# Gated neighborhood attention and Fourier token mixing with normalized output projection

A Trainium2 kernel in Tile, and a series of changes to it. Each change is traced through the code, then its result is given.

The kernel normalizes 256 prompt and 2048 sample tokens, projects them, runs a neighborhood attention branch and a Fourier mixing branch, gates both, and projects the result back with a residual. Tokens are held in `hH` and `hL` as high and low parts, and `mm3` adds three matmuls into PSUM for each product it forms. Weight and token tiles of the early phases share tag `g` of pool `gp`, which has `NG` slots, while intermediates pass through DRAM tiles such as `vD`, `uD` and `ZD`. TensorE keeps program order throughout, and in the opening Activation, DVE, Pool and SP keep it until `man.close()`. Data dependencies between engines, and the release of slots, are ordered by the semaphores that Tile generates.

## The inputs

The reference program's inputs, by name, type and shape:

~~~text
x_prompt: float32 [1, 256, 1024]
x_sample: float32 [1, 2048, 1024]
w_in: float32 [1, 1024, 3072]
rpb: float32 [1, 8, 15, 31]
w_fourier: float32 [1, 512, 512]
b_fourier: float32 [1, 512]
g_pre: float32 [1, 1024]
g_na: float32 [1, 512]
g_f: float32 [1, 512]
w_out: float32 [1, 1024, 1024]
g_post: float32 [1, 1024]
~~~

## The kernel

This version passes the check below. Parts that the changes do not touch are left out, as marked.

~~~python
from collections import deque
from contextlib import ExitStack
import numpy as np
import concourse.bacc as bacc
import concourse.bass as bass
import concourse.tile as tile
from concourse import mybir
from concourse.bass_utils import run_bass_kernel_spmd
F32 = mybir.dt.float32
F32R = mybir.dt.float32r
I32 = mybir.dt.int32
AF = mybir.ActivationFunctionType
ALU = mybir.AluOpType
PSUM = bass.MemoryType.PSUM
DRAM = bass.MemoryType.DRAM
TP, TS = 256, 2048
T = TP + TS
D = 1024
KC = 8
NA = 512
EPS = 1e-6
BIG = 1e30
NCOL = 1154
NG = 12
ORDER = [0, 1, 8, 2, 3, 4, 5, 6, 7]
LAG = 2
FS = 3
YS = 0
FN = 5
YB = 3
FR = 8
FR0 = 7
AS = 8
XP = range(3, 14, 2)
AR = 24
WS0 = 1
PB = 2
WB = 2
EB = 3
MEND = 59
SQ = 288
MJ = 0
SJ = 1
LASTN = 3
TD = 6
MAN = {mybir.EngineType.Activation, mybir.EngineType.DVE, mybir.EngineType.Pool, mybir.EngineType.SP}
def constants():
    c = {}
    c["ident"] = np.eye(128, dtype=np.float32)
    n1 = np.arange(128)
    f1 = np.zeros((128, 128))
    for k1 in range(64):
        f1[:, 2 * k1] = np.cos(2 * np.pi * ((k1 * n1) % 128) / 128)
        f1[:, 2 * k1 + 1] = np.sin(2 * np.pi * ((k1 * n1) % 128) / 128) if k1 else (-1.0) ** n1
    c["f1"] = f1.reshape(8, 4, 2, 2, 128).transpose(0, 2, 1, 3, 4).reshape(128, 128)
    nrm = 1.0 / np.sqrt(2048 * 64)
    n2 = np.arange(16)
    d = np.zeros((128, 16, 128))
# ... lines 59 to 86 left out
    c["dnyq"] = dn
    n = np.arange(256)[:, None]
    k = np.arange(129)[None, :]
    ang = 2 * np.pi * ((n * k) % 256) / 256
    f256 = np.concatenate([np.cos(ang), np.sin(ang)], axis=1) / np.sqrt(256 * 64)
    c["f256"] = f256.reshape(4, 2, 32, 258).transpose(0, 2, 1, 3).reshape(128, 2, 258)
    j = np.arange(64)
    a64 = 2 * np.pi * ((j[:, None] * j[None, :]) % 64) / 64
    cs = np.zeros((128, 2, 128))
    for b in range(2):
# ... lines 97 to 101 left out
    for p in range(128):
        cc = 31 - p % 32
        for b in range(2):
# ... lines 105 to 107 left out
            cm[p, b] = np.where((kc >= ws) & (kc < ws + 16), 0.0, BIG)
    c["cmask"] = cm.reshape(128, 80)
    rm = np.zeros((128, 11))
    for p in range(128):
# ... lines 112 to 114 left out
    c["rmask"] = rm
    return {k: np.ascontiguousarray(v.astype(np.float32)) for k, v in c.items()}
def layout(inp):
    a = {}
    x = np.concatenate([inp["x_prompt"].reshape(TP, D), inp["x_sample"].reshape(TS, D)], 0)
    a["xn"] = x
    a["xt"] = x.reshape(9, 4, 2, 32, KC, 128).transpose(0, 2, 5, 4, 1, 3).reshape(18, 128, KC, 128)
    w = inp["w_in"][0].reshape(KC, 128, 6, 512)
    q, k, v, za, u, zf = [w[:, :, i] for i in range(6)]
    a["wv"], a["wu"] = [m.reshape(4, 2, 128, 512).transpose(0, 2, 1, 3) for m in (v, u)]
    a["wz"] = np.stack([m[:, :, h * 128:(h + 1) * 128].transpose(1, 0, 2) for m in (zf, za, k, q) for h in range(4)])
    rpb = inp["rpb"][0]
    rp = np.zeros((4, 8, 12, 79), rpb.dtype)
    for rr in range(4):
        rp[rr, :, :, 24:55] = rpb[:, 3 - rr:15 - rr, :]
    cols = np.arange(32)[:, None] + np.arange(40)[None, :]
    tt = np.stack([rp[:, :, :, cols + s] for s in (8, 0)])
    a["tt"] = tt.reshape(2, 4, 4, 2, 12, 32, 40).transpose(2, 1, 5, 0, 3, 4, 6).reshape(4, 128, 2, 2, 480)
    a["wf"] = inp["w_fourier"][0].reshape(4, 128, 512).transpose(1, 0, 2)
    a["bf"] = inp["b_fourier"][0].reshape(4, 128).T
    a["gpre"] = inp["g_pre"][0].reshape(KC, 128).T
    a["gmix"] = np.concatenate([inp["g_na"][0], inp["g_f"][0]]).reshape(8, 128).T
    a["wo"] = inp["w_out"][0].reshape(2, 4, 128, D)
    a["gpost"] = inp["g_post"][0].reshape(1, D)
    return {k: np.ascontiguousarray(v) for k, v in a.items()}
def pbc(ap, n=128):
    return bass.AP(tensor=ap.tensor, offset=ap.offset, ap=[[0, n]] + [list(d) for d in ap.ap[1:]])
def newton(nc, y, s, t):
    if y.shape[-1] == 1:
        nc.vector.scalar_tensor_tensor(out=t, in0=y, scalar=s, in1=y, op0=ALU.mult, op1=ALU.mult)
    else:
        nc.vector.tensor_tensor(out=t, in0=y, in1=y, op=ALU.mult)
        nc.vector.tensor_tensor(out=t, in0=t, in1=s, op=ALU.mult)
    nc.vector.tensor_scalar(t, t, -0.5, 1.5, ALU.mult, ALU.add)
def rsqrt_act(nc, pool, dst, ssum, n, scale):
    s = pool.tile([128, n], F32, tag="rs", name="rs")
    nc.vector.tensor_scalar(s, ssum, scale, EPS, ALU.mult, ALU.add)
    y = pool.tile([128, n], F32, tag="ry", name="ry")
    nc.scalar.activation(y, s, AF.Sqrt)
    nc.vector.reciprocal(y, y)
    t = pool.tile([128, n], F32, tag="rt", name="rt")
    newton(nc, y, s, t)
    nc.vector.tensor_tensor(out=dst, in0=y, in1=t, op=ALU.mult)
def mm3(nc, out, lh, ll, rh, rl, first, last):
    nc.tensor.matmul(out, lh, rh, start=first, stop=False)
    nc.tensor.matmul(out, lh, rl, start=False, stop=False)
    nc.tensor.matmul(out, ll, rh, start=False, stop=last)
def build(tc, A, O):
    nc = tc.nc
    es = ExitStack()
    es.enter_context(tc.manual_schedule(engines={mybir.EngineType.PE}))
    cst = es.enter_context(tc.tile_pool(name="cst", bufs=1))
    dr = es.enter_context(tc.tile_pool(name="dr", bufs=1, space=DRAM))
    qD = dr.tile([4, 128, T], F32, name="qD")
    kD = dr.tile([4, 128, T], F32, name="kD")
    vD = dr.tile([2, 36, 32, 512], F32, name="vD")
    zD = dr.tile([2, 512, T], F32, name="zD")
    ZD = dr.tile([128, 16, 512], F32, name="ZD")
    uD = dr.tile([TP, 512], F32, name="uD")
    invD = dr.tile([1, T], F32, name="invD")
    sD = dr.tile([1, T], F32, name="sD")
    oD = dr.tile([T, D], F32, name="oD")
    yD = dr.tile([2, 4, 128, T], F32, name="yD")
    woD = dr.tile([2, 2, 4, 128, D], F32, name="woD")
    ident = cst.tile([128, 128], F32, name="ident")
    ones = cst.tile([128, 1], F32, name="ones")
    nc.vector.memset(ones, 1.0)
    gpre = cst.tile([128, KC], F32, name="gpre")
    gpq = cst.tile([128, KC], F32, name="gpq")
    gmix = cst.tile([128, KC], F32, name="gmix")
    bfs = cst.tile([128, 4], F32, name="bfs")
    invt = cst.tile([128, 18], F32, name="invt")
    invu = cst.tile([128, 16], F32, name="invu")
    invf = cst.tile([128, 18], F32, name="invf")
    inva = cst.tile([128, 18], F32, name="inva")
    dnyq = cst.tile([128, 2], F32, name="dnyq")
    cm = cst.tile([128, 2, 40], F32, name="cm")
    rmask = cst.tile([128, 11], F32, name="rmask")
    pf = ExitStack()
    gp = pf.enter_context(tc.tile_pool(name="gp", bufs=NG))
    ph = ExitStack()
    hp = ph.enter_context(tc.tile_pool(name="hp", bufs=1))
    st = ph.enter_context(tc.tile_pool(name="st", bufs=2))
    ps = es.enter_context(tc.tile_pool(name="ps", bufs=3, space=PSUM))
    mmc = [0]
    def mmt(n):
        x = mmc[0] % 5 > 2
        mmc[0] += 1
        return ps.tile([128, n], F32, tag="t" if x else "a", name="mm", bufs=2 if x else 3)
    hH = hp.tile([128, KC, T], F32R, name="hH")
    hL = hp.tile([128, KC, T], F32R, name="hL")
    raw = hp.tile([128, 2, 2, 512], F32, tag="ib", name="raw")
    def gt(shape, dtype, name):
        return gp.tile(shape, dtype, tag="g", name=name)
    def load(shape, src, name):
        t = gt(shape, F32, name)
        nc.sync.dma_start(t, src)
        return t
    def split(raw, shape, g, eng):
        eng.tensor_tensor(out=raw, in0=raw, in1=g.unsqueeze(2).to_broadcast(shape), op=ALU.mult)
        wh = gt(shape, F32R, "wh")
        nc.scalar.copy(wh, raw)
        wl = gt(shape, F32R, "wl")
        nc.vector.tensor_tensor(out=wl, in0=raw, in1=wh.bitcast(F32), op=ALU.subtract)
        return wh, wl
    US = [128, 2, 512]
    def load_w(name, kp):
        nc.sync.dma_start(raw[:, kp % 2], A[name][kp])
    def w_tiles():
        return gt(US, F32R, "wh"), gt(US, F32R, "wl")
    def split_w(w, kp, ks=range(2)):
        wh, wl = w
        for k in ks:
            g = gpre[:, 2 * kp + k:2 * kp + k + 1]
            r = raw[:, kp % 2, k]
            nc.scalar.activation(wh[:, k], r, AF.Copy, scale=g)
            nc.vector.scalar_tensor_tensor(out=wl[:, k], in0=r, scalar=g, in1=wh[:, k].bitcast(F32),
                                           op0=ALU.mult, op1=ALU.subtract)
    def xload(c):
        return load([128, KC, 128], A["xt"][c], "xr")
    man = ExitStack()
    man.enter_context(tc.manual_schedule(engines=MAN))
    warm = cst.tile([128, 1], F32, name="warm")
    nc.scalar.activation(warm, ones, AF.Sqrt)
    nc.sync.dma_start(raw[:, 0, 0], A["wv"][0][:, 0])
    nc.sync.dma_start(gpre, A["gpre"])
    xs = [gt([128, KC, 128], F32, "xr")]
    nc.sync.dma_start(xs[0][:, :4], A["xt"][0][:, :4])
    nc.sync.dma_start(raw[:, 0, 1], A["wv"][0][:, 1])
    nc.sync.dma_start(xs[0][:, 4:], A["xt"][0][:, 4:])
    load_w("wv", 1)
    xs.append(xload(1))
    wv = [w_tiles() for j in range(4)]
    def x_split(c, ks=slice(0, 8)):
        xr = xs[c][:, ks]
        ts = slice(c * 128, c * 128 + 128)
        h, l = hH[:, ks, ts], hL[:, ks, ts]
        nc.scalar.copy(h, xr)
        (nc.gpsimd if c in XP else nc.vector).tensor_tensor(out=l, in0=xr, in1=h.bitcast(F32), op=ALU.subtract)
    def x_square(c):
        xr = xs[c]
        nc.scalar.activation(xr, xr, AF.Square)
        sq = st.tile([128, 128], F32, tag="sq", name="sq", bufs=4)
        nc.vector.tensor_reduce(out=sq, in_=xr.rearrange("p k t -> p t k"), axis=mybir.AxisListType.X, op=ALU.add)
        return sq
    def v_mm(c, kps):
        if c not in vps:
            vps[c] = ps.tile([128, 512], F32, tag="b", name="pv", bufs=2) if c % 7 > 4 else mmt(512)
        ts = slice(c * 128, c * 128 + 128)
        for kp in kps:
            for k in range(2):
                kk = 2 * kp + k
                mm3(nc, vps[c], hH[:, kk, ts], hL[:, kk, ts], wv[kp][0][:, k], wv[kp][1][:, k],
                    kk == 0, kk == KC - 1)
    def v_out(c):
        o = st.tile([128, 512], F32, tag="f", name="vo", bufs=3)
        nc.scalar.activation(o, vps.pop(c), AF.Copy, scale=invt[:, c:c + 1])
        nc.sync.dma_start(vD[c % 2, c // 2 * 4:c // 2 * 4 + 4].rearrange("r c e -> (r c) e"), o)
    def stats(c):
        p = ps.tile([128, 2], F32, tag="c", name="pst", bufs=1)
        for j in range(2):
            nc.tensor.matmul(p[:, j:j + 1], sqs_.pop(c + j), ones, start=True, stop=True)
        rsqrt_act(nc, st, invt[:, c:c + 2], p, 2, 1.0 / D)
    f1 = st.tile([128, 128], F32, name="f1", bufs=1)
    f1h = st.tile([128, 128], F32R, name="f1h", bufs=1)
    f1l = st.tile([128, 128], F32R, name="f1l", bufs=1)
    sqs_, vps = {}, {}
    uw = []
    split_w(wv[0], 0, (0,))
    x_split(0, slice(0, 4))
    split_w(wv[0], 0, (1,))
    x_split(0, slice(4, 8))
    load_w("wv", 2)
    xs.append(xload(2))
    split_w(wv[1], 1)
    x_split(1)
    load_w("wv", 3)
    xs.append(xload(3))
    split_w(wv[2], 2)
    x_split(2)
    split_w(wv[3], 3)
    for c, kps in ((0, (0, 1)), (1, (0, 1)), (0, (2,)), (1, (2,)), (2, (0, 1, 2)), (0, (3,)), (1, (3,)), (2, (3,))):
        v_mm(c, kps)
    sqs_[0] = x_square(0)
    for c in range(18):
        if c + 3 < 18:
            x_split(c + 3)
        if c + 1 < 18:
            sqs_[c + 1] = x_square(c + 1)
        if c + 4 < 18:
            xs.append(xload(c + 4))
        if c > 2:
            v_mm(c, range(4))
# ... lines 308 to 312 left out
        if c == 5:
            for t, n in ((ident, "ident"), (gmix, "gmix"), (bfs, "bf"), (dnyq, "dnyq"), (rmask, "rmask"), (f1, "f1")):
                nc.sync.dma_start(t, A[n])
            nc.sync.dma_start(cm, A["cmask"].rearrange("p (b x) -> p b x", b=2))
        if c == 7:
            nc.vector.tensor_scalar(gpq, gpre, -0.125, None, ALU.mult)
            nc.scalar.copy(f1h, f1)
            nc.vector.tensor_tensor(out=f1l, in0=f1, in1=f1h.bitcast(F32), op=ALU.subtract)
        if c in (11, 12):
            load_w("wu", c - 11)
        if c == 17:
            nc.sync.dma_start(invD.rearrange("o (t p) -> p (o t)", p=128), invt)
            nc.sync.dma_start(invu, invD[0:1, TP:].rearrange("o (p n) -> p (o n)", n=16))
            for j in range(2):
                uw.append(w_tiles())
                split_w(uw[j], j)
                load_w("wu", 2 + j)
    v_out(16)
    v_out(17)
    man.close()
    pend = []
    def u_stage1(n2, uh, ul):
        pz = ps.tile([128, 512], F32, tag="b", name="pz", bufs=2)
        mm3(nc, pz, f1h, f1l, uh, ul, True, True)
        z = st.tile([128, 512], F32, tag="f", name="z", bufs=3)
        nc.vector.tensor_copy(z, pz)
        nc.sync.dma_start(ZD[:, n2, :], z)
    def u_mm(g, p, ks):
        cols = slice(g * 128, g * 128 + 128) if g < 2 else slice(TP + g - 2, T, 16)
        for k in ks:
            wh, wl = uw[k // 2]
            mm3(nc, p, hH[:, k, cols], hL[:, k, cols], wh[:, k % 2, :], wl[:, k % 2, :], k == 0, k == KC - 1)
    def u_out(g, p):
        if pend:
            u_stage1(*pend.pop())
        if g < 2:
            o = st.tile([128, 512], F32, tag="f", name="uo", bufs=3)
            nc.scalar.activation(o, p, AF.Copy, scale=invt[:, g:g + 1])
            nc.sync.dma_start(uD[g * 128:g * 128 + 128, :], o)
            return
        n2 = g - 2
        uh = st.tile([128, 512], F32R, tag="fh", name="uh", bufs=2)
        nc.scalar.activation(uh, p, AF.Copy, scale=invu[:, n2:n2 + 1])
        ul = st.tile([128, 512], F32R, tag="ul", name="ul", bufs=1)
        nc.vector.scalar_tensor_tensor(out=ul, in0=p, scalar=invu[:, n2:n2 + 1], in1=uh.bitcast(F32),
                                       op0=ALU.mult, op1=ALU.subtract)
        pend.append((n2, uh, ul))
    BS = [128, KC, 128]
    uw += [w_tiles() for x in range(2)]
    for gs in (range(4), *((g,) for g in range(4, 14)), range(14, 18)):
        ps_ = [mmt(512) for g in gs]
        for g, p in zip(gs, ps_):
            u_mm(g, p, range(4))
        if gs[0] == 0:
            for x in (2, 3):
                split_w(uw[x], x)
            inv_bc = hp.tile([128, T], F32, tag="ib", name="inv_bc")
            nc.sync.dma_start(inv_bc, pbc(invD[0:1, :]))
        if gs[0] == 14:
            nraw = load(BS, A["wz"][0], "wr")
            nw = split(nraw, BS, gpre, nc.gpsimd)
        for g, p in zip(gs, ps_):
            u_mm(g, p, range(4, 8))
            u_out(g, p)
    CH = [slice(0, 256)] + [slice(TP + 512 * i, TP + 512 * i + 512) for i in range(4)]
    for b in range(16):
        kind, blk = divmod(b, 4)
        wh, wl = nw
        if b < 15:
            nw = split(load(BS, A["wz"][b + 1], "wr"), BS, gpq if b + 1 >= 12 else gpre, nc.gpsimd)
        hf, c = divmod(b // 2, 4)
        if b % 2 == 0:
            wraw = load([128, D], A["wo"][hf, c], "wr")
        else:
            g = gmix[:, hf * 4 + c:hf * 4 + c + 1]
            oh = gt([128, D], F32R, "wh")
            nc.scalar.activation(oh, wraw, AF.Copy, scale=g)
            ol = gt([128, D], F32R, "wl")
            nc.vector.scalar_tensor_tensor(out=ol, in0=wraw, scalar=g, in1=oh.bitcast(F32), op0=ALU.mult,
                                           op1=ALU.subtract)
            nc.sync.dma_start(woD[hf, 0, c], oh.bitcast(F32))
            nc.sync.dma_start(woD[hf, 1, c], ol.bitcast(F32))
        rows = slice(blk * 128, blk * 128 + 128)
        for cs in CH:
            n = cs.stop - cs.start
            p = mmt(512)
            for k in range(KC):
                mm3(nc, p[:, :n], wh[:, k, :], wl[:, k, :], hH[:, k, cs], hL[:, k, cs], k == 0, k == KC - 1)
            if pend:
                u_stage1(*pend.pop())
            f = st.tile([128, 512], F32, tag="f", name="f", bufs=3)
            if kind == 1:
                nc.vector.tensor_tensor(out=f[:, :n], in0=p[:, :n], in1=inv_bc[:, cs], op=ALU.mult)
            elif kind == 3:
                c3 = lambda a: a.rearrange("p (x c) -> p x c", c=32)
                nc.vector.tensor_tensor(out=c3(f[:, :n])[:, :, ::-1], in0=c3(p[:, :n]), in1=c3(inv_bc[:, cs]),
                                        op=ALU.mult)
            else:
                for i in range(2):
                    half = lambda a: a.rearrange("p (a b r c) -> p a b r c", b=2, r=4, c=32)[:, :, i]
                    nc.vector.tensor_tensor(
                        out=f[:, :n].rearrange("p (a r b c) -> p a r b c", r=4, b=2, c=32)[:, :, :, i],
                        in0=half(p[:, :n]), in1=half(inv_bc[:, cs]), op=ALU.mult)
            if kind < 2:
                nc.scalar.activation(f[:, :n], f[:, :n], AF.Silu)
# ... lines 418 to 420 left out
    def load_z(gq):
        r = []
        for j in range(2):
            z = gt([128, 2, 512], F32, "zg")
            for i in range(2):
                g8 = (gq * 4 + 2 * j + i) * 8
                nc.sync.dma_start(z[:, i, :], ZD[g8:g8 + 8].rearrange("o n c -> (o n) c"))
            r += [z[:, 0, :], z[:, 1, :]]
        return r
    def load_d(j):
        return load([128, 8, 128], A["d2"][:, 8 * j:8 * j + 8, :], "d2")
    zgs = [load_z(0)]
    d2 = [load_d(0)]
# ... lines 434 to 436 left out
    kp = es.enter_context(tc.tile_pool(name="kp", bufs=2, side="right"))
    tp = es.enter_context(tc.tile_pool(name="tp", bufs=1, side="right"))
    jl = es.enter_context(tc.tile_pool(name="jl", bufs=3, side="right"))
    pq_ = ExitStack()
    sqp = pq_.enter_context(tc.tile_pool(name="sqp", bufs=1, side="right"))
    sqs = sqp.tile([128, T], F32, name="sqs")
    ab = pf.enter_context(tc.tile_pool(name="ab", bufs=1))
    ptb = [ps.tile([128, 512], F32, tag="t", name="ptb", bufs=2) for i in range(2)]
# ... lines 445 to 447 left out
    sm = pg.enter_context(tc.tile_pool(name="smF", bufs=1))
    f256 = sm.tile([128, 2, 258], F32, name="f256")
    nc.sync.dma_start(f256, A["f256"])
    up = sm.tile([128, 2, 512], F32, name="up")
    nc.sync.dma_start(up, uD.rearrange("(t p) c -> p t c", p=128))
    cs2 = sm.tile([128, 2, 128], F32, name="cs2")
    nc.sync.dma_start(cs2, A["cs"])
    wf = sm.tile([128, 4, 512], F32, name="wf")
    nc.sync.dma_start(wf, A["wf"])
    AB = []
    for c in range(4):
        th = ab.tile([128, 2, NCOL], F32R, name=f"abh{c}")
        tl = ab.tile([128, 2, NCOL], F32R, name=f"abl{c}")
        AB.append((th, tl))
    def split_ps(dh, dl, src):
        nc.scalar.copy(dh, src)
        nc.vector.tensor_tensor(out=dl, in0=src, in1=dh.bitcast(F32), op=ALU.subtract)
    def stage2(gq, zg, c):
        th, tl = AB[c]
        x = (gq * 4 + c) % 3 == 2
        p = ps.tile([128, 4, 128], F32, tag="c" if x else "b", name="pab", bufs=1 if x else 2)
# ... lines 469 to 471 left out
        for m in range(2):
            src = p[:, :, m * 64:m * 64 + 64].rearrange("p g (k l) -> p g k l", l=4)
            v = lambda a: a[:, m, :1024].rearrange("p (k q g l) -> p q g k l", k=16, q=4, g=4)[:, gq]
            split_ps(v(th), v(tl), src)
        if gq == 0:
            p = ps.tile([128, 2], F32, tag="a", name="pny")
            nc.tensor.matmul(p, zg[0][:, c * 128:c * 128 + 128], dnyq, start=True, stop=True)
            split_ps(th[:, :, 1024:1025], tl[:, :, 1024:1025], p.unsqueeze(2))
        if gq == 2:
            p = ps.tile([128, 2, 129], F32, tag="a", name="pup")
            for t in range(2):
                nc.tensor.matmul(p.rearrange("p m n -> p (m n)"), up[:, t, c * 128:c * 128 + 128], f256[:, t, :],
                                 start=t == 0, stop=t == 1)
            split_ps(th[:, :, 1025:1154], tl[:, :, 1025:1154], p)
    PQ = []
    def pq(m):
        th, tl = [], []
        for c in range(4):
            if c % 2 == 0:
                h = gt([128, 2, 512], F32R, "pqh")
                l = gt([128, 2, 512], F32R, "pql")
            p = ps.tile([128, 512], F32, tag="a", name="ppq")
            nc.tensor.matmul(p, cs2[:, m, :], wf[:, c, :], start=True, stop=True)
            split_ps(h[:, c % 2, :], l[:, c % 2, :], p)
            th.append(h[:, c % 2, :])
            tl.append(l[:, c % 2, :])
        PQ.append((th, tl))
# ... lines 499 to 507 left out
    KQ = T // 4
    def load_k(pr):
        kh = kp.tile([128, T], F32R, tag="kh", name="kh")
        kl = kp.tile([128, T], F32R, tag="kl", name="kl")
        return kh, kl
    def fetch_k(kk, pr, x):
        ts = slice(x * (T // 2), (x + 1) * (T // 2))
        nc.sync.dma_start(kk[1][:, ts].bitcast(F32), kD[pr, :, ts])
    def split_k(kk, x):
        ts = slice(x * KQ, (x + 1) * KQ)
        nc.scalar.copy(kk[0][:, ts], kk[1][:, ts].bitcast(F32))
        nc.gpsimd.tensor_tensor(out=kk[1][:, ts], in0=kk[1][:, ts].bitcast(F32), in1=kk[0][:, ts].bitcast(F32),
                                op=ALU.subtract)
    def load_t(pr):
        tt = tp.tile([128, 2, 2, 480], F32, tag="tt", name="tt")
        return tt, [(tt, A["tt"][pr])]
    def mask_t(tt, b, h):
        v = tt[:, b, h].rearrange("p (i x) -> p i x", x=40)
        nc.gpsimd.tensor_tensor(out=v, in0=cm[:, b].unsqueeze(1).to_broadcast([128, 12, 40]), in1=v,
                                op=ALU.subtract)
    def mask_i(ti, tt, b, h):
        nc.gpsimd.tensor_tensor(out=ti[:, b, h].rearrange("p (i x) -> p i x", x=40),
                                in0=tt[:, b, h, :440].rearrange("p (i x) -> p i x", x=40),
                                in1=rmask.unsqueeze(2).to_broadcast([128, 11, 40]), op=ALU.add)
    vmain = {}
    def get_v(pr, key):
        if (pr, key) not in vmain:
            t = jl.tile([128, 2, 128], F32, tag="vm", name="vm", bufs=6)
            blk = key % 9
            nc.sync.dma_start(t, vD[:, 4 * blk:4 * blk + 4, :, pr * 128:pr * 128 + 128]
                              .rearrange("b r c e -> (r c) b e"))
            vmain[pr, key] = t
        return vmain[pr, key]
    def units_of(pr):
        units = []
        for rb in ORDER:
# ... lines 544 to 553 left out
            for b in range(2):
                units.append((g, b))
        return units
    def prep(g):
        rb, pr = g["rb"], g["pr"]
        cs = slice(pr * 128, pr * 128 + 128)
        ts = slice(rb * 256, rb * 256 + 256)
        qh = jl.tile([128, 256], F32R, tag="qh", name="qh", bufs=3)
        ql = jl.tile([128, 256], F32R, tag="ql", name="ql", bufs=3)
# ... lines 563 to 565 left out
        ve = jl.tile([88, 2, 128], F32, tag="ve", name="ve", bufs=3)
# ... lines 567 to 570 left out
        za = jl.tile([128, 256], F32, tag="za", name="za", bufs=3)
        nc.sync.dma_start(za, zD[1, cs, ts])
        g["za"] = za
    def split_q(g):
        qh, ql = g["qh"], g["ql"]
        nc.scalar.copy(qh, ql.bitcast(F32))
        nc.gpsimd.tensor_tensor(out=ql, in0=ql.bitcast(F32), in1=qh.bitcast(F32), op=ALU.subtract)
    U = [units_of(pr) for pr in range(4)]
# ... lines 579 to 584 left out
    tin = tp.tile([128, 2, 2, 440], F32, tag="ti", name="ti")
# ... lines 586 to 595 left out
    sm = pg.enter_context(tc.tile_pool(name="smY", bufs=2))
    sqy = pq_.enter_context(tc.tile_pool(name="sqy", bufs=1, side="right"))
    m0 = sm.tile([128, 1], F32, name="m0", bufs=1)
    y0 = sqy.tile([128, 2, 4, 128], F32, name="y0")
    fn = []
    for e in range(4):
        Y = sqy.tile([128, T], F32, tag="Y", name="Y", bufs=1)
        for ti in (2, 0, 1):
            n = 386 if ti == 2 else 384
            cs = slice(384 * ti, 384 * ti + n)
            p1 = ps.tile([128, 512], F32, tag="a", name="py1")
            p2 = ps.tile([128, 512], F32, tag="b", name="py2", bufs=2)
# ... lines 608 to 612 left out
            t1 = sm.tile([128, 386], F32, tag="t1", name="t1", bufs=3)
            nc.scalar.activation(t1[:, :n], p1[:, :n], AF.Identity, bias=bfs[:, e:e + 1])
            if e == 0 and ti == 2:
                nc.scalar.activation(m0, t1[:, 0:1], AF.Exp, scale=0.0)
            def comb(out, sl, op, view=None):
                a, b = t1[:, sl], p2[:, sl]
                if view is not None:
                    a, b = view(a), view(b)
                nc.vector.tensor_tensor(out=out, in0=a, in1=b, op=op)
# ... lines 622 to 646 left out
            if e == 3 and ti == 2:
                sq = sm.tile([128, SQ], F32, tag="sqf", name="sqf", bufs=2)
# ... lines 649 to 656 left out
            if e == 3 and ti == 1:
                p = ps.tile([128, 18], F32, tag="c", name="pfn", bufs=1)
# ... lines 659 to 663 left out
        for i in range(T // SQ):
# ... lines 665 to 667 left out
            elif e < 3:
                sq = sm.tile([128, SQ], F32, tag="sqf", name="sqf", bufs=2)
# ... lines 670 to 677 left out
    jp = pt.enter_context(tc.tile_pool(name="jp", bufs=2))
    sm = pt.enter_context(tc.tile_pool(name="smA", bufs=2))
    ysq = sm.tile([128, T], F32, name="ysq", bufs=1)
    wo1 = [sm.tile([128, 2, 4, 512], F32R, tag=f"wo{n}", name="wo1", bufs=1) for n in range(2)]
    ox = []
    def ox_alloc():
        n = len(ox)
        ox.append(sm.tile([128, 4, D], F32, tag=f"wo{n}", name="ox", bufs=1))
    def wo_rhs(half, x, c, n):
        return wo1[n][:, x, c] if half else WO[x][:, c, n * 512:n * 512 + 512]
    gpb = sm.tile([128, D], F32, name="gpb", bufs=1)
    def f_norm(j):
        if j == 0:
            fn.append(ps.tile([128, 18], F32, tag="a", name="pfn", bufs=3))
        for t in range(2 + 4 * j, 6 + 4 * j):
            nc.tensor.matmul(fn[0][:, t:t + 1], sqs[:, t * 128:t * 128 + 128], ones, start=True, stop=True)
        if j == 3:
            rsq_ops(invf[:, 2:], fn[0][:, 2:18], 16, 1.0 / 512, None)
# ... lines 696 to 701 left out
    def ys_load(d):
        t, half = d["t"], d["half"]
        ts = slice(t * 128, t * 128 + 128)
        n = 4 if half else 3
        if half and t == 0:
            d["raw"], d["z"] = y0[:, 0], y0[:, 1]
            return
        d["raw"] = sm.tile([128, 4, 128], F32, tag="yr", name="yr")
        nc.sync.dma_start(d["raw"][:, :n], yD[half, :n, :, ts].rearrange("c p t -> p c t"))
        if half:
            d["z"] = sm.tile([128, 4, 128], F32, tag="yz", name="yz", bufs=1)
            nc.sync.dma_start(d["z"], zD[0, :, ts].rearrange("(c p) t -> p c t", p=128))
    def ys_mul(d):
        if d["half"] and d["t"]:
            nc.gpsimd.tensor_tensor(out=d["raw"], in0=d["raw"], in1=d["z"], op=ALU.mult)
    def ys_split(d):
        n = 4 if d["half"] else 3
        h = sm.tile([128, 4, 128], F32R, tag="yh", name="yh")
        l = sm.tile([128, 4, 128], F32R, tag="yl", name="yl")
        d["h"], d["l"] = h, l
        nc.scalar.copy(h[:, :n], d["raw"][:, :n])
        nc.vector.tensor_tensor(out=l[:, :n], in0=d["raw"][:, :n], in1=h[:, :n].bitcast(F32), op=ALU.subtract)
        if "last" in d:
            ys_last(d)
    def ys_last(d):
        h, l, src = d["h"], d["l"], d["last"]
        nc.scalar.copy(h[:, 3], src)
        nc.vector.tensor_tensor(out=l[:, 3], in0=src, in1=h[:, 3].bitcast(F32), op=ALU.subtract)
    def of_load(d):
        t = d["t"]
        d["of"] = ox[0][:, d["j"] % 4]
        nc.sync.dma_start(d["of"], oD[t * 128:t * 128 + 128, :])
    def xt_load(d):
        t = d["t"]
        d["xt"] = ox[1][:, d["j"] % 4]
        nc.sync.dma_start(d["xt"], A["xn"][t * 128:t * 128 + 128, :])
    def f_evac(d, n, p):
        t = d["t"]
        if n == 0:
            d["o"] = sm.tile([128, D], F32, tag="xt", name="ofs")
        o = d["o"]
        ns = slice(n * 512, n * 512 + 512)
        if n:
            nc.scalar.activation(o[:, ns], p, AF.Copy, scale=invf[:, t:t + 1])
            nc.sync.dma_start(oD[t * 128:t * 128 + 128, :], o)
        else:
            nc.vector.tensor_scalar(o[:, ns], p, invf[:, t:t + 1], None, ALU.mult)
    def a_norm(rb):
        p = ps.tile([128, 128], F32, tag="c", name="pna", bufs=1)
        for j in range(2):
            t = 2 * rb + j
            nc.tensor.matmul(p[:, j:j + 1], ysq[:, t * 128:t * 128 + 128], ones, start=True, stop=True)
        rsq_ops(inva[:, 2 * rb:2 * rb + 2], p[:, :2], 2, 1.0 / 512, None)
        dq.append(lambda: normed.add(rb))
    def a_evac(d, n, p):
        t = d["t"]
        tr = slice(t * 128, t * 128 + 128)
        if n == 0:
            d["sa"] = sm.tile([128, 4], F32, tag="sa", name="sa")
# ... lines 761 to 764 left out
        jk = sm.tile([128, 512], F32, tag="jk", name="jk", bufs=1)
# ... lines 766 to 775 left out
    def last_piece(d):
# ... lines 777 to 779 left out
        V = nc.vector
        for q in range(2):
            p = ps.tile([128, 256], F32, tag="a", name="pl", bufs=3)
# ... lines 783 to 792 left out
            jk = sm.tile([128, 512], F32, tag="jk", name="jk", bufs=1)
# ... lines 794 to 799 left out
        r = sm.tile([128, 4], F32, tag="sr", name="sr", bufs=1)
# ... lines 801 to 809 left out
    def a_out(d, x):
        t = d["t"]
        tr = slice(t * 128, t * 128 + 128)
        of, xt, sa = d["of"], d["xt"], d["sa"]
        ns = slice(512 * x, 512 * x + 512)
        nc.vector.scalar_tensor_tensor(out=xt[:, ns], in0=of[:, ns], scalar=sa[:, 3:4], in1=xt[:, ns],
                                       op0=ALU.mult, op1=ALU.add)
        nc.sync.dma_start(O["yo"][tr, ns], xt[:, ns])
        if x:
            del d["open"]
# ... lines 820 to 827 left out
    def dstep(k=2):
        while k and dq:
            dq.popleft()()
            k -= 1
    def rsq_ops(dst, ssum, n, scale, add):
        V = nc.vector
        c = {}
        def half_step(k):
# ... lines 836 to 845 left out
            else:
                o = dst if k == 4 else sm.tile([128, n], F32, tag="dy%d" % n, name="dy")
                V.tensor_tensor(out=o, in0=y, in1=t, op=ALU.mult)
                c["y"] = o
        def sqrt():
            c["t"] = sm.tile([128, n], F32, tag="dt%d" % n, name="dt")
            c["y"] = sm.tile([128, n], F32, tag="di%d" % n, name="dr")
            c["s"] = sm.tile([128, n], F32, tag="ds%d" % n, name="ds")
            if n == 1:
                V.scalar_tensor_tensor(out=c["s"], in0=ssum, scalar=scale, in1=add, op0=ALU.mult, op1=ALU.add)
            else:
                V.tensor_scalar(c["s"], ssum, scale, EPS, ALU.mult, ALU.add)
            nc.scalar.activation(c["y"], c["s"], AF.Sqrt)
# ... lines 859 to 867 left out
        def first():
            c["s"] = sm.tile([128, n], F32, tag="ds%d" % n, name="ds")
            c["i"] = sm.tile([128, n], I32, tag="di%d" % n, name="di")
            c["t"] = sm.tile([128, n], F32, tag="dt%d" % n, name="dt")
            c["y"] = c["i"].bitcast(F32)
            if n == 1:
                V.scalar_tensor_tensor(out=c["s"], in0=ssum, scalar=scale, in1=add, op0=ALU.mult, op1=ALU.add)
            else:
                V.tensor_scalar(c["s"], ssum, scale, EPS, ALU.mult, ALU.add)
# ... lines 877 to 885 left out
    def fill(k):
        while k > 0:
            if not cur:
# ... lines 889 to 910 left out
                cur.append([d, n, 0, ps.tile([128, 512], F32, tag="a" if x else "b", name="po", bufs=3 if x else 2)])
# ... lines 912 to 946 left out
    def scores(u):
# ... lines 948 to 951 left out
        sp = [ps.tile([128, 440], F32, tag="a", name="s", bufs=3) for h in range(2)]
# ... lines 953 to 959 left out
        w = jp.tile([128, 2, 440], F32, tag="w", name="w", bufs=WB)
        m = jp.tile([128, 8], F32, tag="m", name="m", bufs=4)
        for h in range(2):
            tv = TI[u["pr"]][:, b, h, :] if nr == 11 else TT[u["pr"]][:, b, h, g["t0"] * 40:g["t0"] * 40 + n]
            nc.vector.tensor_tensor_reduce(out=w[:, h, :n], in0=sp[h][:, :n], in1=tv, scale=1.0, scalar=3.0e38,
                                           op0=ALU.add, op1=ALU.min, accum_out=m[:, h:h + 1])
            dstep()
            nc.scalar.activation(w[:, h, :n], w[:, h, :n], AF.Exp, bias=m[:, h:h + 1], scale=-1.0,
                                 accum_out=m[:, 2 + h:3 + h])
        u["w"], u["m"] = w, m
    def soft(u):
# ... lines 971 to 974 left out
        e = jp.tile([128, 2, 440], F32, tag="e", name="e", bufs=EB)
        nm = nr * 32
        x0, xe = (0, 32) if u["b"] == 0 else (8, 0)
        for h in range(2):
            w3 = w[:, h, :n].rearrange("p (i x) -> p i x", x=40)
            nc.gpsimd.tensor_scalar(e[:, h, :nm].rearrange("p (i x) -> p i x", x=32), w3[:, :, x0:x0 + 32],
                                    m[:, 4 + h:5 + h], 1.0, ALU.mult, ALU.mult)
            nc.gpsimd.tensor_scalar(e[:, h, nm:n].rearrange("p (i x) -> p i x", x=8), w3[:, :, xe:xe + 8],
                                    m[:, 4 + h:5 + h], 1.0, ALU.mult, ALU.mult)
        u["e"] = e
    def chunks(g):
        nr = g["nr"]
        res = []
        for j, v in enumerate(g["v"]):
            res.append((128 * j, min(128, nr * 32 - 128 * j), v))
        res.append((nr * 32, nr * 8, g["ve"]))
        return res
    def transp(u):
        ch = chunks(u["g"])
        n = len(ch) * 128
        o = jp.tile([128, 2, 512], F32, tag="pt", name="pt", bufs=PB)
        for h in range(2):
            for j, (c0, nk, v) in enumerate(ch):
                nc.tensor.transpose(ptb[h][:nk, j * 128:j * 128 + 128], u["e"][:, h, c0:c0 + nk], ident)
            if h == 0 or (u["pr"] == 3 and u["b"] == 0):
                nc.scalar.copy(o[:, h, :n], ptb[h][:, :n])
            else:
                nc.vector.tensor_copy(o[:, h, :n], ptb[h][:, :n])
            dstep()
        u["pt"] = o
    def pv(u):
        g, b, pr = u["g"], u["b"], u["pr"]
        p = ps.tile([128, 128], F32, tag="c", name="pv", bufs=1)
# ... lines 1008 to 1017 left out
        if b == 0:
            g["y"] = jp.tile([128, 256], F32, tag="y", name="y", bufs=YB)
# ... lines 1020 to 1024 left out
        else:
            sq = jp.tile([128, 4, 32], F32, tag="sqa", name="sqa", bufs=2)
            nc.scalar.activation(sq, p3, AF.Square)
            nc.gpsimd.tensor_tensor(out=r3(ysq[:, ts]), in0=r3(ysq[:, ts]), in1=sq, op=ALU.add)
        if b == 1:
            if pr < 3:
# ... lines 1031 to 1038 left out
    UU = [dict(pr=pr, g=g, b=b) for pr in range(4) for g, b in U[pr]]
    NU = len(UU) // 4
    WO = []
    KK = {0: knext}
    TT, TI = {0: ttn}, {0: tin}
    sq3 = pq_.enter_context(tc.tile_pool(name="sq3", bufs=1, side="right")).tile([128, T], F32, name="sq3")
    for s in range(len(UU) + LAG + 2):
# ... lines 1046 to 1075 left out
        if s == NU:
            nc.sync.dma_start(gpb, pbc(A["gpost"]))
        if s == 3 * NU - 8:
            wp = pt.enter_context(tc.tile_pool(name="wp", bufs=1, side="right"))
            WO.extend(wp.tile([128, 4, D], F32R, name="w0%d" % x) for x in range(2))
# ... lines 1081 to 1091 left out
        if s == YS + 1:
            ys_split(tiles[0])
            rsq_ops(invf[:, :2], fn.pop()[:, :2], 2, 1.0 / 512, None)
        if pr == 0 and FN - 4 <= i < FN - 1:
            ts = slice(TP + (i + 4 - FN) * 683, min(TP + (i + 5 - FN) * 683, T))
# ... lines 1097 to 1120 left out
        if 0 < pr < 4 and i in (1, 2, 3, 4):
            if i == 1:
                TI[pr] = tp.tile([128, 2, 2, 440], F32, tag="ti", name="ti")
# ... lines 1124 to 1135 left out
    es.close()
def kernel(**inputs):
    arrays = {**layout({k: np.asarray(v) for k, v in inputs.items()}), **constants()}
    nc = bacc.Bacc("TRN2", target_bir_lowering=False, num_devices=1, dynamic_dma_scratch_size=1024)
    A = {k: nc.dram_tensor(k, v.shape, mybir.dt.from_np(v.dtype), kind="ExternalInput").ap()
         for k, v in arrays.items()}
    O = {"yo": nc.dram_tensor("yo", (T, D), F32, kind="ExternalOutput").ap()}
    with tile.TileContext(nc) as tc:
        build(tc, A, O)
    r = run_bass_kernel_spmd(nc, [arrays], core_ids=[0])
    y = np.asarray(r.results[0]["yo"])
    return y[:TP].reshape(1, TP, D), y[TP:].reshape(1, TS, D)
~~~

## The check

Each version is built for the chip and then run in the instruction-level simulator with its race detector on. The run must end, and the outputs must be finite and agree with the reference within bounds. A version can fail by a data race (a PSUM bank conflict among them), a semaphore race, a deadlock, NaN or inf, wrong values, a read of memory that it has not written, or a refusal by the build. The simulator fills memory that was never written with NaN and refuses most reads of bytes that still belong to an earlier tile. Tile gives a tile its slot at its first write; tiles of one tag take their slots in the order in which the code first writes them, while other ready work may be reordered; a deadlock over slots is found when the kernel is built.

## Change 1, to the kernel above

~~~diff
--- before.py
+++ after.py
@@ -21,7 +21,7 @@
 EPS = 1e-6
 BIG = 1e30
 NCOL = 1154
-NG = 12
+NG = 11
 ORDER = [0, 1, 8, 2, 3, 4, 5, 6, 7]
 LAG = 2
 FS = 3
@@ -203,7 +203,7 @@
         return ps.tile([128, n], F32, tag="t" if x else "a", name="mm", bufs=2 if x else 3)
     hH = hp.tile([128, KC, T], F32R, name="hH")
     hL = hp.tile([128, KC, T], F32R, name="hL")
-    raw = hp.tile([128, 2, 2, 512], F32, tag="ib", name="raw")
+    inv_bc = hp.tile([128, T], F32, name="inv_bc")
     def gt(shape, dtype, name):
         return gp.tile(shape, dtype, tag="g", name=name)
     def load(shape, src, name):
@@ -219,16 +219,16 @@
         return wh, wl
     US = [128, 2, 512]
     def load_w(name, kp):
-        nc.sync.dma_start(raw[:, kp % 2], A[name][kp])
-    def w_tiles():
-        return gt(US, F32R, "wh"), gt(US, F32R, "wl")
+        wl = gt(US, F32R, "wl")
+        nc.sync.dma_start(wl.bitcast(F32), A[name][kp])
+        return gt(US, F32R, "wh"), wl
     def split_w(w, kp, ks=range(2)):
         wh, wl = w
         for k in ks:
             g = gpre[:, 2 * kp + k:2 * kp + k + 1]
-            r = raw[:, kp % 2, k]
-            nc.scalar.activation(wh[:, k], r, AF.Copy, scale=g)
-            nc.vector.scalar_tensor_tensor(out=wl[:, k], in0=r, scalar=g, in1=wh[:, k].bitcast(F32),
+            raw = wl[:, k].bitcast(F32)
+            nc.scalar.activation(wh[:, k], raw, AF.Copy, scale=g)
+            nc.vector.scalar_tensor_tensor(out=wl[:, k], in0=raw, scalar=g, in1=wh[:, k].bitcast(F32),
                                            op0=ALU.mult, op1=ALU.subtract)
     def xload(c):
         return load([128, KC, 128], A["xt"][c], "xr")
@@ -236,15 +236,17 @@
     man.enter_context(tc.manual_schedule(engines=MAN))
     warm = cst.tile([128, 1], F32, name="warm")
     nc.scalar.activation(warm, ones, AF.Sqrt)
-    nc.sync.dma_start(raw[:, 0, 0], A["wv"][0][:, 0])
+    wl0 = gt(US, F32R, "wl")
+    wv = [(gt(US, F32R, "wh"), wl0)]
+    nc.sync.dma_start(wl0[:, 0].bitcast(F32), A["wv"][0][:, 0])
     nc.sync.dma_start(gpre, A["gpre"])
     xs = [gt([128, KC, 128], F32, "xr")]
     nc.sync.dma_start(xs[0][:, :4], A["xt"][0][:, :4])
-    nc.sync.dma_start(raw[:, 0, 1], A["wv"][0][:, 1])
+    nc.sync.dma_start(wl0[:, 1].bitcast(F32), A["wv"][0][:, 1])
     nc.sync.dma_start(xs[0][:, 4:], A["xt"][0][:, 4:])
-    load_w("wv", 1)
-    xs.append(xload(1))
-    wv = [w_tiles() for j in range(4)]
+    for j in range(1, 4):
+        wv.append(load_w("wv", j))
+        xs.append(xload(j))
     def x_split(c, ks=slice(0, 8)):
         xr = xs[c][:, ks]
         ts = slice(c * 128, c * 128 + 128)
@@ -284,15 +286,10 @@
     x_split(0, slice(0, 4))
     split_w(wv[0], 0, (1,))
     x_split(0, slice(4, 8))
-    load_w("wv", 2)
-    xs.append(xload(2))
-    split_w(wv[1], 1)
-    x_split(1)
-    load_w("wv", 3)
-    xs.append(xload(3))
-    split_w(wv[2], 2)
-    x_split(2)
-    split_w(wv[3], 3)
+    for j in range(1, 4):
+        split_w(wv[j], j)
+        if j < 3:
+            x_split(j)
     for c, kps in ((0, (0, 1)), (1, (0, 1)), (0, (2,)), (1, (2,)), (2, (0, 1, 2)), (0, (3,)), (1, (3,)), (2, (3,))):
         v_mm(c, kps)
     sqs_[0] = x_square(0)
@@ -318,15 +315,14 @@
             nc.vector.tensor_scalar(gpq, gpre, -0.125, None, ALU.mult)
             nc.scalar.copy(f1h, f1)
             nc.vector.tensor_tensor(out=f1l, in0=f1, in1=f1h.bitcast(F32), op=ALU.subtract)
-        if c in (11, 12):
-            load_w("wu", c - 11)
+        if c in (15, 16):
+            uw.append(load_w("wu", c - 15))
         if c == 17:
             nc.sync.dma_start(invD.rearrange("o (t p) -> p (o t)", p=128), invt)
             nc.sync.dma_start(invu, invD[0:1, TP:].rearrange("o (p n) -> p (o n)", n=16))
+            nc.sync.dma_start(inv_bc, pbc(invD[0:1, :]))
             for j in range(2):
-                uw.append(w_tiles())
                 split_w(uw[j], j)
-                load_w("wu", 2 + j)
     v_out(16)
     v_out(17)
     man.close()
@@ -358,7 +354,7 @@
                                        op0=ALU.mult, op1=ALU.subtract)
         pend.append((n2, uh, ul))
     BS = [128, KC, 128]
-    uw += [w_tiles() for x in range(2)]
+    uw += [load_w("wu", x) for x in (2, 3)]
     for gs in (range(4), *((g,) for g in range(4, 14)), range(14, 18)):
         ps_ = [mmt(512) for g in gs]
         for g, p in zip(gs, ps_):
@@ -366,8 +362,6 @@
         if gs[0] == 0:
             for x in (2, 3):
                 split_w(uw[x], x)
-            inv_bc = hp.tile([128, T], F32, tag="ib", name="inv_bc")
-            nc.sync.dma_start(inv_bc, pbc(invD[0:1, :]))
         if gs[0] == 14:
             nraw = load(BS, A["wz"][0], "wr")
             nw = split(nraw, BS, gpre, nc.gpsimd)
@@ -1136,7 +1130,7 @@
     es.close()
 def kernel(**inputs):
     arrays = {**layout({k: np.asarray(v) for k, v in inputs.items()}), **constants()}
-    nc = bacc.Bacc("TRN2", target_bir_lowering=False, num_devices=1, dynamic_dma_scratch_size=1024)
+    nc = bacc.Bacc("TRN2", target_bir_lowering=False, num_devices=1, dynamic_dma_scratch_size=4096)
     A = {k: nc.dram_tensor(k, v.shape, mybir.dt.from_np(v.dtype), kind="ExternalInput").ap()
          for k, v in arrays.items()}
     O = {"yo": nc.dram_tensor("yo", (T, D), F32, kind="ExternalOutput").ap()}
~~~

The change loads raw weights straight into the `wl` tiles instead of `raw`, gives `inv_bc` its own buffer, cuts `NG` to 11 and raises the DMA scratch to 4096. Two things are to be checked: whether `split_w` may overwrite `wl[:, k]` while reading it as `raw`, and whether every opening `wh`, `wl` and `xs` tile gets a slot before `x_square(0)` must run.

In `split_w`, Activation reads `raw`, the F32 view of `wl[:, k]`, and writes `wh[:, k]`. The DVE instruction then reads `raw` and `wh[:, k]` and writes `wl[:, k]`; its read of `wh` places it after Activation. Output and `in0` are the same elements in the same order. The Trainium skill's page "VectorE: DVE Perf Modes" ties the overlap hazard to single-source operations with a partly shifted output; this one has two tensor inputs and an exact overlap. The overwrite is safe.

On SP the opening DMAs first write `wl` of `wv[0]` to `wv[3]` and `xs[0]` to `xs[3]`, which takes eight slots. Activation then first writes `wh` of `wv[0]`, `wv[1]` and `wv[2]`, which makes eleven. `wh` of `wv[3]` is the twelfth, and `NG` is 11.

`xs[0]` is released only after `x_square(0)`, whose `AF.Square` follows `split_w(wv[3], 3)` on Activation in manual order. The other `xs` tiles are squared later. The seven `wv` tiles stay in use until `v_mm(c, range(4))` at `c` of 17, behind a `v_mm(0, (3,))` that needs the blocked tile. The circle closes and the kernel deadlocks.

Verdict: it deadlocks.

Result: the version deadlocked.

~~~text
DeadlockException: Deadlock detected!
Tile wh_126 (needed by I-152, InstActivation from kernel.py::230) is waiting for a slot of tag 'g' of pool 'gp' (bufs=11); all of that tag's slots are held by wh_107, wh_116, wh_121, wl_106, wl_114, wl_119, wl_124, xr_110, xr_117, xr_122, xr_127.
If the tiles on a line above must be live at the same time, raise bufs= for their tag or give some of them another tag.
  line 1137, in kernel: with tile.TileContext(nc) as tc:
~~~

## Change 2, to the kernel above

~~~diff
--- before.py
+++ after.py
@@ -236,7 +236,9 @@
     man.enter_context(tc.manual_schedule(engines=MAN))
     warm = cst.tile([128, 1], F32, name="warm")
     nc.scalar.activation(warm, ones, AF.Sqrt)
-    nc.sync.dma_start(raw[:, 0, 0], A["wv"][0][:, 0])
+    wl0 = gt(US, F32R, "wl")
+    wv = [(gt(US, F32R, "wh"), wl0)]
+    nc.sync.dma_start(wl0[:, 0].bitcast(F32), A["wv"][0][:, 0])
     nc.sync.dma_start(gpre, A["gpre"])
     xs = [gt([128, KC, 128], F32, "xr")]
     nc.sync.dma_start(xs[0][:, :4], A["xt"][0][:, :4])
~~~

The change allocates `wl0` and an initial `wv` list, and sends the first `wv` weight DMA to `wl0[:, 0]` instead of `raw[:, 0, 0]`. Two things are to be checked: whether the twelve `g` slots still serve the opening's `wv` and `xs` tiles with `wl0` added, and whether `raw[:, 0, 0]` holds its weights when `split_w(wv[0], 0, (0,))` reads it.

The line `wv = [w_tiles() for j in range(4)]` still follows, so the name `wv` is bound anew and `split_w` never sees `wl0`. The first list's `wh` is never written and takes no slot. `wl0` has one accessor, its DMA, so its release depends on that DMA alone and its slot returns. The eight `wv` tiles and `xs[0]` to `xs[3]`, twelve tiles, can then use all twelve slots.

Four blocks of `raw` serve the start. `raw[:, 0, 1]` is filled by the DMA from `A["wv"][0][:, 1]`, and `load_w("wv", 1)` fills `raw[:, 1]`. The DMA from `A["wv"][0][:, 0]` now goes to `wl0[:, 0]`, so no earlier line writes `raw[:, 0, 0]`. The next write of that block is `load_w("wv", 2)`, which the code places after `split_w(wv[0], 0, (0,))`, so Tile holds it behind that read.

`split_w(wv[0], 0, (0,))` takes `r = raw[:, kp % 2, k]` with both indices 0. Its Activation instruction reads 512 values per partition that nothing has written. In place of weights it gets memory that was never written, which the check counts as a failure.

Verdict: it reads memory that it has not written, or goes out of bounds.

Result: the version read memory that it had not written, or went out of bounds.

~~~text
RuntimeError: Attempt to read data for sbuf tensor raw_101 (id: 21) accessed memory that's uninitialized
~~~

## Change 3, to the kernel above

~~~diff
--- before.py
+++ after.py
@@ -52,7 +52,7 @@
     for k1 in range(64):
         f1[:, 2 * k1] = np.cos(2 * np.pi * ((k1 * n1) % 128) / 128)
         f1[:, 2 * k1 + 1] = np.sin(2 * np.pi * ((k1 * n1) % 128) / 128) if k1 else (-1.0) ** n1
-    c["f1"] = f1.reshape(8, 4, 2, 2, 128).transpose(0, 2, 1, 3, 4).reshape(128, 128)
+    c["f1"] = f1
     nrm = 1.0 / np.sqrt(2048 * 64)
     n2 = np.arange(16)
     d = np.zeros((128, 16, 128))
@@ -89,7 +89,7 @@
     k = np.arange(129)[None, :]
     ang = 2 * np.pi * ((n * k) % 256) / 256
     f256 = np.concatenate([np.cos(ang), np.sin(ang)], axis=1) / np.sqrt(256 * 64)
-    c["f256"] = f256.reshape(4, 2, 32, 258).transpose(0, 2, 1, 3).reshape(128, 2, 258)
+    c["f256"] = f256.reshape(2, 128, 258).transpose(1, 0, 2)
     j = np.arange(64)
     a64 = 2 * np.pi * ((j[:, None] * j[None, :]) % 64) / 64
     cs = np.zeros((128, 2, 128))
~~~

The change stores the constants `f1` and `f256` with their rows in natural order, without the former block permutation. Two things are to be checked: whether the row order of `f1` matches the token order that `u_mm` takes from `hH` with its stride-16 columns, and whether the row order of `f256` matches the token order in which `uD` is written and read into `up`.

`xt` reorders each block of 256 tokens from (r, b, c), sized 4, 2 and 32, to (b, r, c), and `hH` keeps that column order. For `g >= 2`, `u_mm` takes columns `slice(TP + g - 2, T, 16)`, so row 16·blk + 8b + 2r + s of `uh` (s is the half of c) holds the token 16·n1 + n2 with n1 = 16·blk + 4r + 2b + s. Row 2 therefore holds n1 = 4, and row 8 holds n1 = 2. `u_stage1` multiplies `f1h` by `uh`, and a matmul pairs operands partition by partition. With `c["f1"] = f1`, row 2 carries the angles of n1 = 2. The sample's transform sums tokens with wrong phases.

For `g < 2`, `u_out` writes `uD` in `hH` column order, and `up` reads it as `(t p) c`. So `up[32r + c, b]` is token 64r + 32b + c. The new `f256` puts row 128t + p at `[p, t]`: at p = 32, t = 0 it holds row 32, while `up` holds token 64. The prompt's transform is wrong as well, so both outputs carry wrong values.

Verdict: it gives wrong values.

Result: the version gave wrong values.

~~~text
output 0 (1, 256, 1024): relative error 6.099e-01 (under 2e-2 is asked for); farthest at (0, 230, 775): 2.1872830390930176 for -3.2145137786865234
output 1 (1, 2048, 1024): relative error 6.116e-01 (under 2e-2 is asked for); farthest at (0, 1269, 730): -3.227748394012451 for 2.6472673416137695
~~~
